# A change to a kernel

A Trainium2 kernel in raw Bass. Each change is traced through the code before it is run; then its result is given, and at the end why.

## The inputs

From the reference program:

~~~python
D_MODEL = 1024
BATCH = 1
SEQ = 1024
DEPTH = 1
DEC_BATCH = 8
DEC_SEQ = 1
PAST_LEN = 2048
PAGE_SIZE = 128
N_HEADS = 8
HEAD_DIM = 64
ATTN_WIDTH = N_HEADS * HEAD_DIM
IDX_HEADS = 4
IDX_DIM = 64
TOPK_MAX = 256
QUERY_BLOCK = 128
ROPE_THETA = 500000.0
ROPE_FRACTION = 4
CHUNK = 128
GMLP_GROUPS = 4
GMLP_WIDTH = D_MODEL // 2
N_GROUPS = 4
EXPERTS_PER_GROUP = 8
EXPERT_DIM = D_MODEL // 4
TOP_K_IN_GROUP = 2
LN_EPS = 1e-5
DEEPNORM_ALPHA = (2 * DEPTH) ** 0.25
DEEPNORM_BETA = (8 * DEPTH) ** -0.25
NEG_INF = -1e30
kernel_name = 'hybrid_dsa_gmlp_hmoe_decode_step'
~~~

The reference program's inputs, by name, type and shape:

~~~text
x_prompt: float32 [1, 1024, 1024]
x_sample: float32 [8, 1, 1024]
cache_k: float32 [160, 128, 8, 64]
cache_v: float32 [160, 128, 8, 64]
cache_kidx: float32 [160, 128, 64]
page_table: int32 [8, 16]
w_in: float32 [1024, 4932]
gate_bias: float32 [2, 1024]
ln_v_g: float32 [512]
ln_v_b: float32 [512]
w_spatial: float32 [4, 128, 128]
b_spatial: float32 [4, 128]
w_branch_a: float32 [512, 1024]
w_branch_b: float32 [512, 1024]
w_o: float32 [1024, 1024]
ln1_g: float32 [1024]
ln1_b: float32 [1024]
w_router_group: float32 [1024, 4]
b_router_group: float32 [4]
w_router_expert: float32 [4, 1024, 8]
b_router_expert: float32 [4, 8]
w_expert_gate: float32 [4, 8, 1024, 256]
w_expert_up: float32 [4, 8, 1024, 256]
w_expert_down: float32 [4, 8, 256, 1024]
ln2_g: float32 [1024]
ln2_b: float32 [1024]
~~~

## The kernel

This version passes the check below. Parts that the changes do not touch are left out, as marked.

~~~python
from contextlib import ExitStack
import numpy as np
import concourse.bass as bass
from concourse import mybir
F32 = mybir.dt.float32
BF16 = mybir.dt.bfloat16
I32 = mybir.dt.int32
U32 = mybir.dt.uint32
ALU = mybir.AluOpType
ACT = mybir.ActivationFunctionType
AX = mybir.AxisListType
P = 128
D = 1024
KC = D // P
SEQ = 1024
N_SAMPLE = 8
NT = SEQ // P
# ... lines 18 to 20 left out
HD = 64
AW = HEADS * HD
IDX_HEADS = 4
# ... lines 24 to 30 left out
GW = 512
# ... lines 32 to 40 left out
class Chain:
    def __init__(self, eng, sem, start=0):
        self.eng, self.sem, self.n = eng, sem, start
    def __call__(self, ins, wait=True):
        ins.then_inc(self.sem, 1)
# ... lines 46 to 51 stand in the diff
    FEW = 32
    with nc.cleanup_on_exit(), ExitStack() as ctx:
        def sb(name, shape, dt=F32):
            return ctx.enter_context(nc.sbuf_tensor(name, shape, dt))
# ... lines 56 to 62 stand in the diff
        qki = sb("qkiT", [P, 3, SEQ + N_SAMPLE])
        x_few = sb("x_few", [P, KC, FEW])
        z = [sb(f"z{j}", [P, ZW]) for j in range(2)]
# ... lines 66 to 71 left out
        table = sb("page_table", [1, N_SAMPLE * PAGES], I32)
        qi_diag = sb("qi_diag", [P, PAIRS * (BH + 2 * IDX_HEADS)])
        ki_own = sb("ki_own", [P, PAIRS])
        wi_rows = sb("wi_rows", [N_SAMPLE, N_SAMPLE, IDX_HEADS])
        wi_diag = sb("wi_diag", [BH, N_SAMPLE])
        ps = ctx.enter_context(nc.psum_tensor("ps_front", [P, 8, 512], F32))
        TURN, DOT = 2, 4
        FEW_BANK, WI_BANK = 6, 7
        cols = [(0, AW), (AW, 2 * AW), (IDX0, W_QKVI), (2 * AW, 3 * AW)]
        FIRST_BANKS = (0, 1, 4, 5)
        w_in = [sem(f"w_in{k}") for k in range(KC)]
        x_in = [sem(f"x_in{t}") for t in range(NT)]
        few_in, rest_in, const_in, table_in = sem("x_few_in"), sem("x_rest_in"), sem("const_in"), sem("table_in")
        lower_in, upper_in = ([sem(f"kidx_{half}_in{j}") for j in range(2)] for half in ("lower", "upper"))
        early_in = sem("w_uv_early_in")
        few_cleared = sem("few_cleared")
        acc_full = sem("acc_full")
        acc_read = sem("acc_read")
# ... lines 90 to 100 left out
        few_scored = sem("few_scored")
        few_read = sem("few_score_read")
# ... lines 103 to 108 stand in the diff
        TURN_FEW, PICK, TURN_WI, OWN_DOT, SCORE, LAST_SCORE = (1, 0), (1, 1), (1, 2), (4, 3), (5, 0), (5, 1)
        AFTER_FEW = 4
        def chunk_no(t, c):
            return 1 + 3 * t + c
        block = ctx.enter_context(nc.Block())
        def load_pages(eng, i, odd):
            with eng.Fori(0, PAGES) as n:
                page = eng.value_load(table[0:1, bass.ds(n + (odd * PAIRS + i) * PAGES, 1)],
                                      min_val=0, max_val=ins["kidx_pool"].shape[0] - 1)
                eng.dma_start(kidx[i % 2][odd * HD:(odd + 1) * HD, bass.ds(n * P, P)],
# ... lines 119 to 130 left out
        def _(sp):
            def load_x(t):
                sp.dma_start(x_all[:, :, t * P:(t + 1) * P], ins["x_tiles"][t]).then_inc(x_in[t], 16)
            sp.dma_start(x_few[:], ins["x_tiles"][NT, :, :, 0:FEW]).then_inc(few_in, 16)
# ... lines 135 to 145 left out
            sp.dma_start(x_all[:, :, SEQ:], ins["x_tiles"][NT, :, :, 0:N_SAMPLE]).then_inc(rest_in, 16)
            sp.wait_ge(table_in, 16)
            sp.wait_ge(roped, 1)
            sp.dma_start(outs["k_all"][SEQ:, :], zs[FEW:FEW + N_SAMPLE, :]).then_inc(few_out, 16)
            sp.dma_start(outs["kidx_all"][SEQ:, :],
                         zs[2 * FEW:2 * FEW + N_SAMPLE, IDX_HEADS * HD:(IDX_HEADS + 1) * HD]).then_inc(few_out, 16)
            sp.dma_start(outs["v_all"][SEQ:, :], zs[3 * FEW:3 * FEW + N_SAMPLE, :]).then_inc(few_out, 16)
            for t in range(NT):
# ... lines 154 to 157 left out
                sp.wait_ge(acc_read, AFTER_FEW + 5 * t + 5)
# ... lines 159 to 163 left out
                if t == NT - 2:
                    sp.wait_ge(few_scored, 5)
                    for k in range(KC // 2):
                        sp.dma_start(keep["w_uv"](k), ins["w_uv"][:, k, :]).then_inc(early_in, 16)
            sp.wait_ge(acc_full, 1 + 4 * NT)
            for k in range(KC // 2, KC):
                sp.dma_start(keep["w_uv"](k), ins["w_uv"][:, k, :]).then_inc(keep["w_uv_in"][k], 16)
            for j in range(2):
                sp.wait_ge(stored[j], 48 * NT // 2)
            sp.wait_ge(few_out, 48)
            sp.wait_ge(rest_in, 16)
            sp.wait_ge(early_in, 16 * KC // 2)
        @block.tensor
        def _(pe):
# ... lines 178 to 196 left out
            def make(t, g):
                if g == 0:
                    pe.wait_ge(x_in[t], 16)
                pe.wait_ge(acc_read, AFTER_FEW + 5 * (t - 1) + (4, 5, 6, 7)[g])
# ... lines 201 to 211 left out
            def turn(t):
                pe.wait_ge(roped, t + 2)
                for c, heads in enumerate((range(2 * HEADS, ROPE_HEADS + 1, 2), range(0, HEADS, 2), range(HEADS, 2 * HEADS, 2))):
                    no = chunk_no(t, c)
                    if no >= 2:
                        pe.wait_ge(turned_read, no - 1)
# ... lines 218 to 221 left out
            def pick():
                pe.wait_ge(turned_read, 1)
                pe.wait_ge(acc_read, AFTER_FEW + 4)
                for h, to in ((h, to) for h in range(IDX_HEADS) for to in (0, HD)):
                    half = (h % 2) * HD
# ... lines 227 to 233 left out
            def few_dot(i):
                if i == 0:
                    pe.wait_ge(diag_ready, 4)
                    pe.wait_ge(acc_read, AFTER_FEW + 5)
# ... lines 238 to 249 left out
            def few_score(c):
                pe.wait_ge(few_rectified, 5)
                bank, width = (DOT + c, 512) if c < 4 else (DOT, 1)
                nc.tensor.matmul(ps[0:N_SAMPLE, bank, 0:width], wi_diag[:], relu_s[:, c * 512:c * 512 + width],
                                 start=True, stop=True).then_inc(few_scored, 1)
            def score_dots(n):
                t, p = units[n]
# ... lines 257 to 261 left out
                for c in range(0, width, 512):
                    c1 = min(width, c + 512)
                    for e in range(2):
                        mm = nc.tensor.matmul(ps[:, DOT + 2 * e + c // 512, 0:c1 - c],
                                              qki[e * HD:(e + 1) * HD, p, t * P:(t + 1) * P],
# ... lines 267 to 272 stand in the diff
                    make(t, g)
                    if (t, g) == TURN_FEW:
# ... lines 275 to 291 left out
                    if (t, g) in unit_at:
                        score_dots(unit_at[t, g])
# ... lines 294 to 299 stand in the diff
                act.wait_ge(acc_full, 1)
                act.wait_ge(few_cleared, 1)
                wide = W_QKVI - IDX0
                nc.scalar.copy(zs[:, 0:wide], ps[:, FEW_BANK, 0:wide]).then_inc(acc_read, 1)
                for rows in (slice(0, 2 * FEW), slice(3 * FEW, 4 * FEW)):
                    nc.scalar.copy(zs[rows, wide:], ps[rows, FEW_BANK, wide:AW]).then_inc(acc_read, 1)
                act.wait_ge(picked, 1)
                nc.scalar.mul(wi[0:N_SAMPLE, TILES - 1, :], ps[0:N_SAMPLE, WI_BANK, 0:IDX_HEADS],
                              HD ** -0.5 * IDX_HEADS ** -0.5).then_inc(acc_read, 1)
            def read(t, g):
                bank = FIRST_BANKS[g] if t == 0 else g % 2
# ... lines 311 to 316 left out
                if g < 2:
                    nc.scalar.copy(z[t % 2][:, g * AW:(g + 1) * AW], ps[:, bank, :]).then_inc(acc_read, 1)
                elif g == 2:
                    nc.scalar.copy(z[t % 2][:, 2 * AW:ROPE_HEADS * HD],
                                   ps[:, bank, 0:W_QKVI - IDX0 - IDX_HEADS]).then_inc(acc_read, 1)
                    nc.scalar.mul(wi[:, t, :], ps[:, bank, W_QKVI - IDX0 - IDX_HEADS:W_QKVI - IDX0],
                                  HD ** -0.5 * IDX_HEADS ** -0.5).then_inc(acc_read, 1)
                else:
                    nc.scalar.copy(vb[t % 2][:], ps[:, bank, :]).then_inc(acc_read, 1)
# ... lines 326 to 334 left out
            def read_score(c, n):
                act.wait_ge(few_scored, n)
                bank, width = (DOT + c, 512) if c < 4 else (DOT, 1)
                nc.scalar.copy(score_s[:, c * 512:c * 512 + width], ps[0:N_SAMPLE, bank, 0:width]).then_inc(few_read, 1)
# ... lines 339 to 341 left out
            for t in range(NT):
                for g in range(4):
# ... lines 344 to 352 left out
                    if (t, g) == SCORE:
                        for n, c in enumerate((4, 1, 2, 3)):
                            read_score(c, n + 1)
                    if (t, g) == LAST_SCORE:
                        read_score(0, 5)
                    if (t, g) in unit_at:
# ... lines 359 to 364 stand in the diff
            def rotate(rows, heads, t):
                x1, x2 = heads[:, :, 0:ROT_HALF], heads[:, :, ROT_HALF:2 * ROT_HALF]
# ... lines 367 to 375 left out
            def rotate_few():
                dve.wait_ge(acc_read, 3)
                rotate(slice(0, 3 * FEW), zs[0:3 * FEW, :].rearrange("p (h d) -> p h d", d=HD), TILES - 1)
                own = zs[2 * FEW:3 * FEW, :]
                nc.vector.tensor_copy(own[:, (IDX_HEADS + 1) * HD:(IDX_HEADS + 2) * HD],
                                      own[:, IDX_HEADS * HD:(IDX_HEADS + 1) * HD]).then_inc(roped, 1)
            def rotate_tile(t):
                dve.wait_ge(acc_read, AFTER_FEW + 5 * t + 3)
# ... lines 384 to 386 left out
            def read_few_turned():
                dve.wait_ge(turned_full, 1)
                piece = ps[:, TURN, :].rearrange("p (n q) -> p n q", q=P)
                step(nc.vector.tensor_copy(qT[:, :, SEQ:], piece[:, :, 0:N_SAMPLE]), wait=False)
                nc.vector.tensor_copy(qki[:, :, SEQ:], piece[:, 0:3, 2 * FEW:2 * FEW + N_SAMPLE]).then_inc(turned_read, 1)
            def read_turned(t):
                for c, (to, n) in enumerate(((qki, 3), (qT, 4), (kT, 4))):
                    no = chunk_no(t, c)
                    dve.wait_ge(turned_full, no + 1)
                    nc.vector.tensor_copy(to[:, :, t * P:(t + 1) * P],
                                          ps[:, TURN + no % 2, 0:n * P].rearrange("p (n q) -> p n q", q=P)).then_inc(turned_read, 1)
            def make_diagonals():
                dve.wait_ge(picked, 2)
                for odd, q0 in enumerate((0, HD)):
                    to = qi_diag[q0:q0 + HD, :].rearrange("p (i s) -> p i s", s=BH + 2 * IDX_HEADS)
                    own = ps[q0:q0 + HD, WI_BANK, 0:BH].rearrange("p (h i two) -> p two i h", h=IDX_HEADS, two=2)
                    step(nc.vector.tensor_copy(to[:, :, odd * IDX_HEADS:(odd + 1) * IDX_HEADS], own[:, odd]), wait=False)
# ... lines 404 to 406 left out
                dve.wait_ge(acc_read, AFTER_FEW)
                nc.vector.tensor_tensor(wi_rows[:], ident[0:N_SAMPLE, 0:N_SAMPLE].unsqueeze(2).to_broadcast(spread),
                                        wi[0:N_SAMPLE, TILES - 1:TILES, :].to_broadcast(spread), ALU.mult).then_inc(diag_ready, 1)
            def read_wi():
                dve.wait_ge(wi_turned, 1)
                nc.vector.tensor_copy(wi_diag[:], ps[0:BH, FEW_BANK, 0:N_SAMPLE]).then_inc(diag_ready, 1)
            def sum_heads(n):
                t, p = units[n]
                dve.wait_ge(acc_read, AFTER_FEW + 5 * t + 4)
# ... lines 416 to 451 left out
def wait_alone(eng, sem, value, idle):
    eng.wait_ge(sem, value)
    eng.sem_inc(idle, 1)
def staggered(eng, n, stages, par=2, loop=True):
    deep = max(d for d, _ in stages)
    def at(s, j, runs):
# ... lines 458 to 460 left out
    whole = (n - deep) // par if loop else 0
# ... lines 462 to 470 left out
PIECES = [(n * PIECE, PIECE) for n in range(3)]
def choose_keys_and_gate(nc, ins, outs, keep, scratch):
    with nc.cleanup_on_exit(), ExitStack() as ctx:
        def sb(name, shape, dt=F32):
            return ctx.enter_context(nc.sbuf_tensor(name, shape, dt))
        def sem(name):
            return nc.alloc_semaphore(name)
        ident, score, score_s = keep["ident"], keep["score"], keep["score_s"]
        x_all, front, w_uv = keep["x_all"], keep["front"], keep["w_uv"]
# ... lines 480 to 489 left out
        vb = [sb(f"vb{j}", [P, GW]) for j in range(2)]
        stat = [sb(f"stat{j}", [P, 4]) for j in range(2)]
        minus_half = sb("minus_half", [P, 1])
        ln_v = sb("ln_v", [P, 2, GW])
# ... lines 494 to 497 left out
        N_SEARCH = NT - TOPK // P + 1
# ... lines 499 to 510 left out
        waste = spare.bitcast(BF16)
        counted = spare[0:N_SAMPLE, 0:PAST]
        hot = [spare[:, PAST * j:PAST * (1 + j)].bitcast(BF16).rearrange("p (g n) -> p g n", g=PAGES)
               for j in range(2)]
# ... lines 515 to 524 stand in the diff
        uv_read = sem("uv_read")
        act_step = sem("act_step")
        few_step = sem("few_step")
# ... lines 528 to 533 left out
        gm_turned = sem("gm_turned")
        gm_read = sem("gm_read")
        w_gate_in = [sem(f"w_gate_in{j}") for j in range(2)]
# ... lines 537 to 543 stand in the diff
        place_turned = sem("place_turned")
        hot_ready = sem("hot_ready")
        hot_used = sem("hot_used")
        idle = [sem(f"idle{n}") for n in range(3)]
        block = ctx.enter_context(nc.Block())
        N_CONST = 11
        @block.sync
        def _(sp):
            for to, name in ((w_sp[:], "w_spatial_t"), (ln_v[:, 0, :], "ln_v_g"), (ln_v[:, 1, :], "ln_v_b"),
# ... lines 553 to 555 left out
                src = ins[name]
                sp.dma_start(to, src.to_broadcast([P, src.shape[1]]) if src.shape[0] == 1 else src).then_inc(const_in, 16)
# ... lines 558 to 571 stand in the diff
                    sp.wait_ge(gates_full, blk * 9 + 9)
                    sp.dma_start(w_gate[j], ins["w_gate"][bass.ds(blk + 2, 1)]).then_inc(w_gate_in[j], 16)
            with sp.Fori(0, KC // 2 - 1) as i:
                for j in range(2):
                    store(i * 2 + j, j, False)
            for j in range(2):
# ... lines 578 to 601 stand in the diff
                if i == 1:
                    pe.wait_ge(masked, 1)
                pe.wait_ge(normed, i + 1)
                pe.wait_ge(biased, i * GROUPS)
                for g in range(GROUPS):
                    mm = nc.tensor.matmul(ps[:, MIX, g * P:(g + 1) * P], w_sp[:, g, :], vb[i % 2][:, g * P:(g + 1) * P],
                                          start=True, stop=True)
                mm.then_inc(mixed, 1)
            def turn(i):
                n = P if i else N_SAMPLE
                pe.wait_ge(gated, i + 1)
                if i >= 1:
                    pe.wait_ge(gm_read, i)
# ... lines 615 to 621 stand in the diff
                    mix(i - 1)
                    turn(i - 2)
            def last_mix(at, which):
# ... lines 625 to 644 stand in the diff
                                mm = nc.tensor.matmul(ps[:, SETS[at % 2][which], 0:n],
# ... lines 646 to 653 stand in the diff
            def turn_places():
                pe.wait_ge(placed, 1)
                for g in range(PAGES):
                    nc.tensor.transpose(ps[:, MIX, g * N_SAMPLE:(g + 1) * N_SAMPLE], score_s[:, g * P:(g + 1) * P],
# ... lines 658 to 667 stand in the diff
                            mm = nc.tensor.matmul(ps[:, TURN, b * 4 + half * 2:b * 4 + half * 2 + 2],
# ... lines 669 to 683 stand in the diff
                act.wait_ge(few_step, 5)
                nc.scalar.mul(stats[:, 1:2], stats[:, 0:1], -1.0 / GW).then_inc(few_step, 1)
                act.wait_ge(few_step, 6)
                nc.scalar.activation(squares, v, ACT.Square, bias=stats[:, 1:2], accum_out=stats[:, 2:3]).then_inc(few_step, 1)
                act.wait_ge(few_step, 7)
# ... lines 689 to 699 stand in the diff
                act.wait_ge(act_step, t * 3 + 1)
                nc.scalar.mul(stat[j][:, 1:2], stat[j][:, 0:1], -1.0 / GW).then_inc(act_step, 1)
# ... lines 702 to 704 left out
                nc.scalar.activation(ps[:, V, :], ps[:, V, :], ACT.Square, bias=stat[j][:, 1:2],
                                     accum_out=stat[j][:, 2:3]).then_inc(uv_read, 1)
                act.wait_ge(uv_read, t * 2 + 2)
                nc.scalar.mul(stat[j][:, 2:3], stat[j][:, 2:3], 1.0 / GW).then_inc(act_step, 1)
            def read_mix(i):
# ... lines 710 to 715 left out
                for g in range(GROUPS):
# ... lines 717 to 720 left out
                    else:
                        op = nc.scalar.activation(mixb[:, c], ps[:, MIX, c], ACT.Identity, bias=b_sp[:, 0, g:g + 1])
                    op.then_inc(biased, 1)
            def read_turned(i):
                act.wait_ge(gm_turned, i + 1)
                n, at = (P, (i - 1) * P) if i else (N_SAMPLE, SEQ)
                nc.scalar.copy(gmT[:, :, at:at + n],
                               ps[:, TURN, :].rearrange("p (g q) -> p g q", q=P)[:, :, 0:n]).then_inc(gm_read, 1)
# ... lines 729 to 736 left out
            with act.Fori(0, KC // 2) as i:
                for j in range(2):
# ... lines 739 to 746 stand in the diff
                                                          bias=gate_bias[:, which, bass.ds(i * 2 + j, 1)])
                            else:
                                op = nc.scalar.copy(to, src)
                            op.then_inc(gates_read, 1)
        @block.gpsimd
        def _(pool):
# ... lines 753 to 755 left out
            def normalise(i):
# ... lines 757 to 759 left out
                if i == 0:
                    pool.wait_ge(few_step, 8)
# ... lines 762 to 776 left out
            gate_u(LAST)
            with pool.Fori(0, KC // 2) as i:
# ... lines 779 to 785 stand in the diff
        @block.vector
        def _(dve):
            step = Chain(dve, taken)
            V = nc.vector
            mine = [score[t][:] for t in range(TOPK // P, NT)] + [score_s[:]]
            def column(tile, g, dt=F32):
                return tile[0:mine[g].shape[0], g:g + 1].bitcast(dt)
            def count_all(compare):
                at = 0
                for g, s in enumerate(mine):
                    n, width = s.shape
                    at += width
                    V.tensor_scalar(waste[0:n, at - width:at], s, column(bound, g), None, compare, ALU.add,
# ... lines 799 to 809 left out
            with dve.Fori(0, 31) as r:
                done = r * per_round + step.n
                count_all(ALU.is_ge)
                wait_alone(dve, taken, done + N_SEARCH, idle[0])
                V.tensor_scalar(reached[:], number[:], float(TOPK), -1.0, ALU.is_ge, ALU.mult).then_inc(taken, 1)
                wait_alone(dve, taken, done + (N_SEARCH + 1), idle[0])
                V.scalar_tensor_tensor(found_bits[:], reached[:], bit[:], found_bits[:],
                                       ALU.bitwise_and, ALU.bitwise_or).then_inc(taken, 1)
                wait_alone(dve, taken, done + (N_SEARCH + 2), idle[0])
                V.tensor_scalar(bit[:], bit[:], 1, None, ALU.logical_shift_right).then_inc(taken, 1)
                wait_alone(dve, taken, done + (N_SEARCH + 3), idle[0])
                V.scalar_tensor_tensor(bound[:].bitcast(I32), found_bits[:], bit[:], flip[:],
                                       ALU.bitwise_or, ALU.bitwise_xor).then_inc(taken, 1)
                wait_alone(dve, taken, done + (N_SEARCH + 4), idle[0])
# ... lines 824 to 863 left out
def attend(nc, ins, outs, keep, scratch):
    SCALE = HD ** -0.5
    PAIRS = HEADS // 2
    n_qh = N_SAMPLE * HEADS
    with nc.cleanup_on_exit(), ExitStack() as ctx:
        def sb(name, shape, dt=F32):
            return ctx.enter_context(nc.sbuf_tensor(name, shape, dt))
        def sem(name):
            return nc.alloc_semaphore(name)
        ident, qT, kT, v, attnT = (keep[n] for n in ("ident", "qT", "kT", "v", "attnT"))
# ... lines 874 to 891 left out
        ps = ctx.enter_context(nc.psum_tensor("ps_attn", [P, 8, 512], F32))
        TURN, OUT, SHARE = 4, 6, 7
# ... lines 894 to 911 left out
        order = list(reversed(range(NT)))
        units = [(t, hp) for t in order for hp in range(PAIRS)]
        N = len(units)
        LAST = N + 2
        narrow = order.index(3) * PAIRS
        query_at = {narrow + 2 + b: b for b in range(N_SAMPLE)}
        MAX_AT, EXP_AT, PROBS_AT, TURN_AT, WEIGH_AT = (max(query_at) + n for n in (1, 2, 3, 4, 5))
        chunks = [(n, e, c) for n, (t, hp) in enumerate(units) for c in range(0, t + 1, 4) for e in range(2)]
        chunk_of = {key: i for i, key in enumerate(chunks)}
        by = ["act" if c == 0 and (units[n][0] >= 4 or e == 0) else "dve" for n, e, c in chunks]
        copies = [by[:i + 1].count(by[i]) for i in range(len(chunks))]
        def pieces(n, c):
            return min(4, units[n][0] + 1 - c)
        def wait_copied(eng, i):
            eng.wait_ge(copied[by[i]], copies[i])
        def k_of(b, half):
# ... lines 928 to 936 stand in the diff
            sp.dma_start(keep["w_a"][:], ins["w_a"]).then_inc(w_a_in, 16)
            sp.wait_ge(w_a_in, 16)
        @block.gpsimd
        def _(pool):
            def gather(to, name, b, arrived):
                for half in range(2):
                    pool.indirect_dma_start(out=to(b, half), out_offset=None, in_=ins[name],
                                            in_offset=bass.IndirectOffsetOnAxis(ap=rows[:, 2 * b + half:2 * b + half + 1], axis=0)
                                            ).then_inc(arrived, 16)
            def gather_own(to, name, b, arrived):
# ... lines 947 to 952 stand in the diff
            pool.wait_ge(own_ready, 1)
            pool.wait_ge(k_in, 32 * N_SAMPLE)
# ... lines 955 to 965 left out
        def _(pe):
            def make_logits(n):
                t, hp = units[n]
# ... lines 969 to 990 left out
            def weigh(n):
                t, hp = units[n]
                if hp == 0 and n > 0:
                    pe.wait_ge(out_read, order.index(t))
# ... lines 995 to 1003 left out
            def spread_shares(t):
                at = order.index(t)
                pe.wait_ge(inverted, at + 1)
                if at >= 1:
                    pe.wait_ge(shares_in, at)
# ... lines 1009 to 1073 left out
        def copy_chunk(eng, copy, who, n, c):
            for e in range(2):
                i = chunk_of[n, e, c]
                if by[i] == who:
                    if n >= 2:
                        eng.wait_ge(weighted, n - 1)
                    eng.wait_ge(turned, i + 1)
                    wide = pieces(n, c) * P
                    copy(probsT[n % 2][:, e, c * P:c * P + wide],
                         ps[:, TURN + i % 2, 0:wide]).then_inc(copied[who], 1)
        @block.scalar
        def _(act):
            for s in range(LAST):
                if 0 <= s - 1 < N:
                    copy_chunk(act, nc.scalar.copy, "act", s - 1, 0)
                if s < N:
                    t, hp = units[s]
                    for e in range(2):
                        act.wait_ge(masked, 2 * s + e + 1)
                        if hp == 0 and e == 0 and s >= 2 * PAIRS:
                            act.wait_ge(spread, order.index(t) - 1)
# ... lines 1095 to 1102 left out
                if s >= 2 and units[s - 2][1] == PAIRS - 1:
                    at = order.index(units[s - 2][0])
                    act.wait_ge(spread, at + 1)
                    if at >= 1:
                        act.wait_ge(out_read, at)
                    nc.scalar.copy(shares[:], ps[:, SHARE, :]).then_inc(shares_in, 1)
            for g in range(2):
                act.wait_ge(s_out, g + 1)
                nc.scalar.copy(product[g][:], ps[:, 1 + 2 * g, :]).then_inc(s_copied, 1)
# ... lines 1112 to 1117 stand in the diff
            dve.wait_ge(own_in, 16)
            nc.vector.tensor_tensor(own_row[0:1, :], own_f[:], own_b[:], ALU.add).then_inc(own_ready, 1)
            dve.wait_ge(const_in, 16)
            def sample_logits(b):
# ... lines 1122 to 1124 left out
                for half in range(2):
                    step(nc.vector.tensor_tensor(product[half][:], k_of(b, half),
                                                 ps[:, 1 + 2 * (b % 2), :], ALU.mult))
                    last = nc.vector.tensor_reduce(lg[:, half, b * HEADS:(b + 1) * HEADS],
                                                   product[half][:].rearrange("p (h d) -> p h d", d=HD), AX.X, ALU.add)
                    if half == 0:
# ... lines 1131 to 1145 left out
            def share_out(t):
                dve.wait_ge(weighted, (order.index(t) + 1) * PAIRS)
                dve.wait_ge(shares_in, order.index(t) + 1)
# ... lines 1149 to 1151 left out
            for s in range(LAST):
                if s < N:
                    t, hp = units[s]
                    mask = masks[t][:] if t >= TOPK // P else first[:, t * P:t * P + (t + 1) * P]
                    for e in range(2):
                        banks = ps[:, 2 * e:2 * e + 2, :].rearrange("p b c -> p (b c)")[:, 0:(t + 1) * P]
                        dve.wait_ge(logits, 2 * s + e + 1)
                        if s >= 2:
                            dve.wait_ge(turned, chunk_of[s - 2, e, units[s - 2][0] // 4 * 4] + 1)
# ... lines 1161 to 1187 left out
N_EXPERTS = 32
# ... lines 1189 to 1196 left out
def merge_and_route(nc, ins, outs, keep, scratch):
    with nc.cleanup_on_exit(), ExitStack() as ctx:
        def sb(name, shape, dt=F32):
            return ctx.enter_context(nc.sbuf_tensor(name, shape, dt))
        def sem(name):
            return nc.alloc_semaphore(name)
# ... lines 1203 to 1232 left out
        ps = ctx.enter_context(nc.psum_tensor("ps_merge", [P, 8, 512], F32))
# ... lines 1234 to 1256 left out
        units = [(blk, p) for p in range(len(PIECES)) for blk in range(KC)]
        tiles = [TILES - 1] + list(range(NT))
        FEW = 32
# ... lines 1260 to 1263 left out
        def _(sp):
            def load_gates(n):
                blk, p = units[n]
                c0, width = PIECES[p]
                for which, name in ((0, "gate_a"), (1, "merged_b")):
                    sp.dma_start(gates[n % 3][:, which, 0:width],
                                 scratch[name][blk, :, c0:c0 + width]).then_inc(gates_in[n % 3], 16)
# ... lines 1271 to 1322 left out
        def _(pe):
# ... lines 1324 to 1367 left out
            def rank(i):
                pe.wait_ge(picked, i + 1)
                to = ps[:, 3 + i % 2, 0:N_EXPERTS]
# ... lines 1371 to 1401 left out
        def _(dve):
# ... lines 1403 to 1406 left out
            for n, (blk, p) in enumerate(units):
                c0, width = PIECES[p]
                to = mergedT[:, blk, c0:c0 + width]
# ... lines 1410 to 1486 left out
def experts(nc, ins, outs, keep, scratch, chunk, loaded, tag):
    with nc.cleanup_on_exit(), ExitStack() as ctx:
        def sb(name, shape, dt=F32):
            return ctx.enter_context(nc.sbuf_tensor(f"{tag}_{name}", shape, dt))
        def sem(name):
            return nc.alloc_semaphore(f"{tag}_{name}")
# ... lines 1493 to 1502 left out
        ps = ctx.enter_context(nc.psum_tensor(f"{tag}_ps_experts", [P, 8, 512], F32))
# ... lines 1504 to 1687 left out
class Finish:
    def __init__(self, nc, outs, keep, scratch, sb, tag, ps, z):
        HALF = P // 2
        def sem(name):
            return nc.alloc_semaphore(f"{tag}_{name}")
# ... lines 1693 to 1786 left out
        V = nc.vector
        def vector_spread(dve):
# ... lines 1789 to 1793 left out
            for j in range(2):
                own, other = slice(j * HALF, (j + 1) * HALF), slice((1 - j) * HALF, (2 - j) * HALF)
                step(V.tensor_copy(mover[own, :, j], weights[own, j, 0:NT]), wait=False)
                step(V.tensor_copy(mover[other, :, j], ps[other, SWAP, SWAP0:SWAP0 + NT]))
            V.tensor_tensor(spread, both[:].unsqueeze(1).unsqueeze(1).to_broadcast([P, NT, 2, HALF]),
                            mover[:].unsqueeze(3).to_broadcast([P, NT, 2, HALF]), ALU.mult).then_inc(spread_ready, 1)
# ... lines 1800 to 1835 left out
def finish_again(nc, outs, keep, scratch):
    with nc.cleanup_on_exit(), ExitStack() as ctx:
        def sb(name, shape, dt=F32):
            return ctx.enter_context(nc.sbuf_tensor(f"again_{name}", shape, dt))
        ps = ctx.enter_context(nc.psum_tensor("ps_again", [P, 8, 512], F32))
# ... lines 1841 to 1872 left out
def build(nc, ins, outs, scratch):
    with ExitStack() as whole:
        def sb(name, shape, dt=F32, side="left", ctx=whole):
            return ctx.enter_context(nc.sbuf_tensor(name, shape, dt, side=side))
        keep = {"ident": sb("ident", [P, P])}
        with ExitStack() as mixer:
            early = sb("early", [P, 2 * PAST], ctx=mixer)
            keep["early"], keep["v"] = early, early[:].rearrange("p (t n) -> p t n", n=AW)
            for name, shape, dt in (("wi", [P, TILES, IDX_HEADS], F32), ("own_taken", [1, N_SAMPLE], F32),
                                    ("rows", [P, 2 * N_SAMPLE], U32), ("qT", [P, AW // P, SEQ + N_SAMPLE], F32),
                                    ("kT", [P, AW // P, SEQ + N_SAMPLE], F32)):
                keep[name] = sb(name, shape, dt, ctx=mixer)
            keep["score"] = [None] * (TOPK // P) + [sb(f"score{t}", [P, (t + 1) * P], ctx=mixer)
                                                    for t in range(TOPK // P, NT)]
            keep["score_s"] = sb("score_s", [N_SAMPLE, PAST + 1], ctx=mixer)
            with nc.sbuf_tensor("x_all", [P, KC, SEQ + N_SAMPLE], F32, side="right") as keep["x_all"], \
                    nc.sbuf_tensor("front", [P, KC * W_QKVI], F32) as front:
                keep["front"] = front
                keep["w_uv_in"] = [whole.enter_context(nc.semaphore(f"w_uv_in{k}")) for k in range(KC)]
                def w_uv(k):
# ... lines 1893 to 1898 stand in the diff
            keep["w_a"] = sb("w_a", [P, AW // P, D], side="right")
            attend(nc, ins, outs, keep, scratch)
        keep["w_gate_up"] = [sb(f"w_gate_up{j}", [P, KC, 2 * F], side="right") for j in range(W_AHEAD)]
        keep["w_down"] = [sb(f"w_down{j}", [P, F // P, D], side="right") for j in range(W_AHEAD)]
        keep["w_in"] = [whole.enter_context(nc.semaphore(f"w_in_expert{j}")) for j in range(W_BUFS)]
# ... lines 1904 to 1910 left out
        keep["f_const_in"] = whole.enter_context(nc.semaphore("f_const_in"))
# ... lines 1912 to 1914 left out
        experts(nc, ins, outs, keep, scratch, 0, loaded=W_AHEAD, tag="main")
# ... lines 1916 to 1920 left out
def layout(inp):
# ... lines 1922 to 1965 left out
    tile, half, q = number // P, number % P // (P // 2), number % (P // 2)
# ... lines 1967 to 1993 left out
~~~

## The check

Each version is built for the chip and then run in the instruction-level simulator with its race detector on. The run must end, and the outputs must be finite and agree with the reference within bounds. A version can fail by a data race, a semaphore race, a deadlock, NaN or inf, wrong values, a read of memory that it has not written, or a refusal by the build. The simulator fills memory that was never written with NaN and refuses most reads of bytes that still belong to an earlier tile.

## Change 1, to the kernel above

~~~diff
--- before.py
+++ after.py
@@ -46,6 +46,7 @@
         self.n = self.n + 1
         if wait:
             self.eng.wait_ge(self.sem, self.n)
+FEW_UV_BANK, QUARTER = 0, GW // 2
 def project_and_score(nc, ins, outs, keep):
     BH = N_SAMPLE * IDX_HEADS
     PAIRS = N_SAMPLE // 2
@@ -56,7 +57,7 @@
         def sem(name):
             return nc.alloc_semaphore(name)
         ident, wi, score, score_s, x_all, early = (keep[n] for n in ("ident", "wi", "score", "score_s", "x_all", "early"))
-        qT, kT = keep["qT"], keep["kT"]
+        qT, kT, w_uv, w_uv_in = (keep[n] for n in ("qT", "kT", "w_uv", "w_uv_in"))
         w = keep["front"][:, 0:KC * W_QKVI].rearrange("p (k n) -> p k n", k=KC)
         kidx = [early[:, j * PAST:(j + 1) * PAST] for j in range(2)]
         relu_s = early[0:BH, 0:PAST + 1]
@@ -103,6 +104,7 @@
         dots = sem("dots")
         rectified = sem("rectified")
         summed = sem("heads_summed")
+        few_uv_full = sem("few_uv_full")
         units = [(t, p) for t in range(TOPK // P, NT) for p in range(IDX_HEADS // 2)]
         unit_at = {(5 + (n + 2) // 4, (n + 2) % 4): n for n in range(len(units) - 2)}
         dots_at = {(1, 3): 0, (2, 2): 1, (3, 2): 2, (4, 2): 3}
@@ -267,6 +269,18 @@
                                               qki[e * HD:(e + 1) * HD, 2, c:c1], start=True, stop=True)
                         if c1 == width:
                             mm.then_inc(dots, 1)
+            def make_few_uv(ks):
+                for k in ks:
+                    if k == 0:
+                        pe.wait_ge(early_in, 16 * KC // 2)
+                        pe.wait_ge(acc_read, AFTER_FEW + 5 * (NT - 1) + 4)
+                    if k >= KC // 2:
+                        pe.wait_ge(w_uv_in[k], 16)
+                    for g in range(4):
+                        mm = nc.tensor.matmul(ps[g * FEW:g * FEW + N_SAMPLE, FEW_UV_BANK, 0:QUARTER], x_few[:, k, 0:N_SAMPLE],
+                                              w_uv(k)[:, g * QUARTER:(g + 1) * QUARTER], start=(k == 0), stop=(k == KC - 1))
+                if ks[-1] == KC - 1:
+                    mm.then_inc(few_uv_full, 1)
             first_tiles()
             for t in range(1, NT):
                 for g in range(4):
@@ -294,6 +308,7 @@
             turn(NT - 1)
             for n in range(len(units) - 2, len(units)):
                 score_dots(n)
+                make_few_uv(range(0, KC // 2) if n < len(units) - 1 else range(KC // 2, KC))
         @block.scalar
         def _(act):
             def read_first():
@@ -359,6 +374,7 @@
                         rectify(unit_at[t, g])
             for n in range(len(units) - 2, len(units)):
                 rectify(n)
+            act.wait_ge(few_uv_full, 1)
         @block.vector
         def _(dve):
             step = Chain(dve, dve_step)
@@ -515,10 +531,12 @@
         found = sb("found", [P, 2 * N_SAMPLE, 2])
         rows_f = sb("rows_f", [P, 2 * N_SAMPLE])
         ps = ctx.enter_context(nc.psum_tensor("ps_gate", [P, 8, 512], F32))
-        U, V, MIX, TURN = 0, 1, 2, 3
-        FEW_BANK, FEW_SQUARES, FEW, QUARTER = 4, 5, 32, GW // 2
+        U, V, MIX, TURN = (6, FEW_UV_BANK), 1, 2, 3
+        FEW_SQUARES, FEW = 5, 32
         LAST = TILES - 1
         SETS = ((4, 5, 6), (7, 0, 1))
+        def products(at):
+            return (1, 2, 0) if at == 5 else (0, 1, 2)
         const_in = sem("c_const_in")
         w_uv_in, v_in = keep["w_uv_in"], sem("v_back_in")
         uv_full = sem("uv_full")
@@ -537,7 +555,7 @@
         gates_full = sem("gates_full")
         gates_read = sem("gates_read")
         multiplied = sem("multiplied")
-        made_out = [sem(f"made_out{j}") for j in range(2)]
+        made_out = keep["made_out"]
         chunk_out = sem("chunk_out")
         taken = sem("taken")
         placed = sem("placed")
@@ -558,14 +576,16 @@
             sp.dma_start(w_gate[0], ins["w_gate"][0]).then_inc(w_gate_in[0], 16)
             sp.wait_ge(normed, 1)
             sp.dma_start(outs["chunk_v"], vb[0][0:N_SAMPLE, :]).then_inc(chunk_out, 16)
-            sp.wait_ge(uv_full, 1 + NT * 2)
+            sp.wait_ge(uv_full, NT * 2)
             sp.dma_start(w_gate[1], ins["w_gate"][1]).then_inc(w_gate_in[1], 16)
             sp.dma_start(keep["v"][:], outs["v_all"][0:SEQ, :].rearrange("(t p) n -> p t n", p=P)).then_inc(v_in, 16)
             def store(blk, j, last):
                 for p, (c0, n) in enumerate(PIECES):
                     at = j * 3 + p
                     sp.wait_ge(multiplied, (blk - j) * 3 + at + 1)
-                    for which, name in ((0, "gate_a"), (1, "merged_b")):
+                    for which, name in ((1, "merged_b"), (0, "gate_a")):
+                        if at == 5 and which == 0:
+                            sp.wait_ge(gates_read, (blk - j) * 9 + at * 3 + 9)
                         sp.dma_start(scratch[name][bass.ds(blk, 1), :, c0:c0 + n],
                                      made[at % 2][:, which, 0:n]).then_inc(made_out[at % 2], 16)
                 if not last:
@@ -578,24 +598,18 @@
                 store(KC - 2 + j, j, True)
             sp.wait_ge(chunk_out, 16)
             sp.wait_ge(v_in, 16)
-            for j in range(2):
-                sp.wait_ge(made_out[j], 32 * KC * 3 // 2)
         @block.tensor
         def _(pe):
-            def make_few():
-                for k in range(KC):
-                    if k >= KC // 2:
-                        pe.wait_ge(w_uv_in[k], 16)
-                    for g in range(4):
-                        mm = nc.tensor.matmul(ps[g * FEW:g * FEW + N_SAMPLE, FEW_BANK, 0:QUARTER], x_all[:, k, SEQ:SEQ + N_SAMPLE],
-                                              w_uv(k)[:, g * QUARTER:(g + 1) * QUARTER], start=(k == 0), stop=(k == KC - 1))
-                mm.then_inc(uv_full, 1)
             def make_uv(t):
-                for b in (U, V):
-                    if t >= 1:
-                        pe.wait_ge(uv_read, 2 * t - 1 + b)
+                if t == 1:
+                    pe.wait_ge(few_step, 4)
+                if t >= 2:
+                    pe.wait_ge(uv_read, 2 * t - 3)
+                for half, bank in enumerate((U[t % 2], V)):
+                    if half and t >= 1:
+                        pe.wait_ge(uv_read, 2 * t)
                     for k in range(KC):
-                        mm = nc.tensor.matmul(ps[:, b, :], x_all[:, k, t * P:(t + 1) * P], w_uv(k)[:, b * GW:(b + 1) * GW],
+                        mm = nc.tensor.matmul(ps[:, bank, :], x_all[:, k, t * P:(t + 1) * P], w_uv(k)[:, half * GW:(half + 1) * GW],
                                               start=(k == 0), stop=(k == KC - 1))
                     mm.then_inc(uv_full, 1)
             def mix(i):
@@ -615,7 +629,6 @@
                 for g in range(GROUPS):
                     mm = nc.tensor.transpose(ps[:, TURN, g * P:g * P + n], u[i % 2][0:n, g * P:(g + 1) * P], ident[0:n, 0:n])
                 mm.then_inc(gm_turned, 1)
-            make_few()
             for i in range(1, TILES):
                 make_uv(i - 1)
                 if i >= 2:
@@ -625,20 +638,21 @@
                 if (at, which) == (0, 2):
                     turn(LAST - 1)
                     mix(LAST)
+                    pe.wait_ge(uv_read, 2 * NT - 2)
                 if (at, which) == (1, 0):
                     turn(LAST)
                     pe.wait_ge(uv_read, 2 * NT)
                 if (at, which) == (2, 2):
                     pe.wait_ge(gm_read, TILES)
-            def make_gates(i, ahead=None, between=None):
+            def make_gates(i, ahead=None):
                 for j in range(2):
                     pe.wait_ge(w_gate_in[j], i * 16 + 16)
                     for p, (c0, n) in enumerate(PIECES):
                         at = j * 3 + p
-                        for which in range(3):
+                        for which in products(at):
                             if ahead:
                                 ahead(at, which)
-                            pe.wait_ge(gates_read, i * 18 + at * 3 + which + 1)
+                            pe.wait_ge(gates_read, i * 18 + at * 3 + products((at + 4) % 6).index(which) + 1)
                             chunks = KC if which < 2 else GROUPS
                             right = x_all if which < 2 else gmT
                             for k in range(chunks):
@@ -646,8 +660,6 @@
                                                       w_gate[j][:, which * KC + k, :], right[:, k, c0:c0 + n],
                                                       start=(k == 0), stop=(k == chunks - 1))
                             mm.then_inc(gates_full, 1)
-                        if between:
-                            between(at)
             make_gates(0, ahead=last_mix)
             with pe.Fori(1, KC // 2 - 1) as i:
                 make_gates(i)
@@ -658,10 +670,12 @@
                                         ident[0:N_SAMPLE, 0:N_SAMPLE])
                 nc.tensor.transpose(ps[0:1, MIX, 256:256 + N_SAMPLE], score_s[:, PAST:PAST + 1],
                                     ident[0:N_SAMPLE, 0:N_SAMPLE]).then_inc(place_turned, 1)
-            def find_rows(at):
-                if at == 1:
+            seek_at = {(3, 0): 0, (3, 1): 1, (3, 2): 2, (4, 1): 3, (4, 2): 4, (5, 1): 5, (5, 2): 6, (5, 0): 7}
+            def find_rows(at, which):
+                if (at, which) == (2, 1):
                     turn_places()
-                for b in ((), (), (0, 1), (2, 3), (4, 5), (6, 7))[at]:
+                if (at, which) in seek_at:
+                    b = seek_at[at, which]
                     pe.wait_ge(hot_ready, b + 1)
                     for half in range(2):
                         for g in range(PAGES):
@@ -669,15 +683,14 @@
                                                   hot[b % 2][:, g, half * P:(half + 1) * P],
                                                   ids[:, b, g, :], start=(g == 0), stop=(g == PAGES - 1))
                     mm.then_inc(hot_used, 1)
-            make_gates(KC // 2 - 1, between=find_rows)
+            make_gates(KC // 2 - 1, ahead=find_rows)
         @block.scalar
         def _(act):
             act.sem_inc(gates_read, 6)
             def read_few():
-                act.wait_ge(uv_full, 1)
                 for g, to in enumerate((u[0], u[0], vb[0], vb[0])):
                     c = slice(g % 2 * QUARTER, (g % 2 + 1) * QUARTER)
-                    nc.scalar.copy(to[0:N_SAMPLE, c], ps[g * FEW:g * FEW + N_SAMPLE, FEW_BANK, 0:QUARTER]).then_inc(few_step, 1)
+                    nc.scalar.copy(to[0:N_SAMPLE, c], ps[g * FEW:g * FEW + N_SAMPLE, FEW_UV_BANK, 0:QUARTER]).then_inc(few_step, 1)
                 squares, stats, v = ps[0:N_SAMPLE, FEW_SQUARES, :], stat[0][0:N_SAMPLE, :], vb[0][0:N_SAMPLE, :]
                 act.wait_ge(few_step, 4)
                 nc.scalar.activation(squares, v, ACT.Copy, accum_out=stats[:, 0:1]).then_inc(few_step, 1)
@@ -689,11 +702,11 @@
                 nc.scalar.mul(stats[:, 2:3], stats[:, 2:3], 1.0 / GW).then_inc(few_step, 1)
             def read_uv(i):
                 t, j = i - 1, i % 2
-                act.wait_ge(uv_full, 2 * t + 2)
+                act.wait_ge(uv_full, 2 * t + 1)
                 if i >= 2:
                     act.wait_ge(gm_turned, i - 1)
-                nc.scalar.copy(u[j][:], ps[:, U, :]).then_inc(uv_read, 1)
-                act.wait_ge(uv_full, 2 * t + 3)
+                nc.scalar.copy(u[j][:], ps[:, U[t % 2], :]).then_inc(uv_read, 1)
+                act.wait_ge(uv_full, 2 * t + 2)
                 if i == 2:
                     act.wait_ge(chunk_out, 16)
                 nc.scalar.activation(vb[j][:], ps[:, V, :], ACT.Copy, accum_out=stat[j][:, 0:1]).then_inc(act_step, 1)
@@ -739,8 +752,8 @@
                     for p, (c0, n) in enumerate(PIECES):
                         at = j * 3 + p
                         act.wait_ge(made_out[at % 2], i * 96 + at // 2 * 32)
-                        for which in range(3):
-                            wait_alone(act, gates_full, i * 18 + at * 3 + which + 1, idle[1])
+                        for no, which in enumerate(products(at)):
+                            wait_alone(act, gates_full, i * 18 + at * 3 + no + 1, idle[1])
                             src, to = ps[:, SETS[at % 2][which], 0:n], made[at % 2][:, which, 0:n]
                             if which < 2:
                                 op = nc.scalar.activation(to, src, ACT.Sigmoid,
@@ -779,7 +792,7 @@
                 for j in range(2):
                     for p, (c0, n) in enumerate(PIECES):
                         at = j * 3 + p
-                        pool.wait_ge(gates_read, i * 18 + at * 3 + 9)
+                        pool.wait_ge(gates_read, i * 18 + at * 3 + (8 if at == 5 else 9))
                         m = made[at % 2]
                         nc.gpsimd.tensor_tensor(m[:, 1, 0:n], m[:, 1, 0:n], m[:, 2, 0:n],
                                                 ALU.mult).then_inc(multiplied, 1)
@@ -928,9 +941,13 @@
             return k_half[b // (N_SAMPLE // 2)][:, 2 * (b % (N_SAMPLE // 2)) + half, :]
         def v_of(b, half):
             return v_sel[:, 2 * b + half, :]
+        def wait_for_gates_stored(eng):
+            for j in range(2):
+                eng.wait_ge(keep["made_out"][j], 32 * KC * 3 // 2)
         block = ctx.enter_context(nc.Block())
         @block.sync
         def _(sp):
+            wait_for_gates_stored(sp)
             sp.dma_start(first[:], ins["first_masks"]).then_inc(const_in, 16)
             sp.dma_start(own_b[:], ins["rank"][:, 0:N_SAMPLE]).then_inc(own_in, 16)
             sp.wait_ge(lg_ready, N_SAMPLE // 2)
@@ -947,6 +964,7 @@
                 pool.indirect_dma_start(out=to(b, 0)[0:2, :], out_offset=None, in_=outs[name],
                                         in_offset=bass.IndirectOffsetOnAxis(ap=own_row[:, b:b + 1], axis=0),
                                         bounds_check=SEQ + N_SAMPLE - 1, oob_is_err=False).then_inc(arrived, 16)
+            wait_for_gates_stored(pool)
             for b in range(N_SAMPLE):
                 pool.wait_ge(masked, 2 * b + 1)
                 gather(k_of, "cache_k", b, k_in)
@@ -1112,6 +1130,7 @@
         @block.vector
         def _(dve):
             step = Chain(dve, dve_step)
+            wait_for_gates_stored(dve)
             step(nc.vector.memset(own_row[:], 1 << 20))
             step(nc.vector.tensor_scalar(own_f[:], own_taken[:], -float(1 << 20), float((1 << 20) + SEQ - 1), ALU.mult, ALU.add))
             step(nc.vector.memset(probT_s[:, :, n_qh:], 0.0), wait=False)
@@ -1893,6 +1912,7 @@
                     home = early if k < KC // 2 else front
                     return home[:, k % (KC // 2) * 2 * GW:(k % (KC // 2) + 1) * 2 * GW]
                 keep["w_uv"] = w_uv
+                keep["made_out"] = [whole.enter_context(nc.semaphore(f"made_out{j}")) for j in range(2)]
                 project_and_score(nc, ins, outs, keep)
                 choose_keys_and_gate(nc, ins, outs, keep, scratch)
             keep["attnT"] = sb("attnT", [P, AW // P, SEQ + N_SAMPLE], side="right")
~~~

### Trace

1. The hunks in order.
- New constants `FEW_UV_BANK` = 0, `QUARTER` = 256; `w_uv`, `w_uv_in` taken from `keep`; new semaphore `few_uv_full`.
- `make_few_uv` on PE in phase 1: reads `x_few`, `w_uv(k)`, writes `ps[g*32:g*32+8, 0, 0:256]`; called after each of the last two `score_dots`.
- ACT ends phase 1 with `wait_ge(few_uv_full, 1)`.
- Phase 2: `U` = (6, 0), `products(at)`, `made_out` from `keep`.
- SP: `uv_full` count 16, store order swapped, extra `gates_read` wait at `at == 5`, final `made_out` waits removed.
- PE: `make_few` removed, new `make_uv` waits, `uv_read` wait in `last_mix`, new `gates_read` formula, `find_rows` moved to `ahead`.
- ACT: `read_few` loses its `uv_full` wait and reads bank 0; `read_uv` counts shift; gate order follows `products`.
- Pool: wait 8 at `at == 5`.
- `attend`: SP, Pool and DVE wait on `made_out`; `build` allocates it.

2. `make_few_uv`, operands. `early_in` must reach 16*8//2 = 64; four DMAs give 64, the full count. For k = 4..7, `w_uv_in[k]` gets 16 from SP after `acc_full` ≥ 33, which PE produces in the `make` loop before these calls, so no cycle forms. `x_few` is loaded under `few_in`; the PE wait on it is in left-out lines. Outputs start at partitions 0, 32, 64, 96, one quadrant each. The Trainium skill, "PSUM — Partial Sum Buffer", states that `first_mm` clears bits per bank and quadrant and that groups in different quadrants are independent, so four `start=(k == 0)` matmuls do not disturb each other.

3. Is bank 0 free at k = 0? The wait is `acc_read` ≥ 4 + 35 + 4 = 43. `read(7, g)` increments give 40, 41, then 42 and 43 for g = 2 on bank `g % 2` = 0. Increment 44 is g = 3 on bank 1. Both readers of bank 0 are covered. The `score_dots` between the two halves writes banks `DOT + 2*e + c//512` = 4..7, so the open group in bank 0 survives.

4. `read_few` reads `ps[..., FEW_UV_BANK, 0:QUARTER]` where `ps` is now `ps_gate`. Who writes those bytes under that name? Nobody: `make_few_uv` wrote them through `ps_front`, which is released when phase 1's `ExitStack` closes. Both tensors are [128, 8, 512] fp32, 16 KiB per partition, the whole PSUM, so the addresses coincide and the data is physically there. Order is given by `act.wait_ge(few_uv_full, 1)`, earlier on the same ACT queue. Ownership is the fault: the first copy in `read_few` has no wait before it, and the bytes were last written under the earlier tensor. The first write to bank 0 of `ps_gate` is `make_uv(1)`, held by `few_step` ≥ 4, that is after these four copies. The simulator refuses most reads of bytes that still belong to an earlier tile, and this read is of such bytes on every schedule.

5. `make_uv` and `read_uv`. `uv_full` gives 2t+1 for U and 2t+2 for V; ACT waits exactly those; the total 16 matches SP. `uv_read` gives 2t+1 after the U copy and 2t+2 after the Square on V. For t = 2, bank 6 needs U of tile 0: 2*2−3 = 1. For t = 7, bank 0 needs tile 5: 11. V at t = 7 waits 14, the Square of tile 6. For t = 0, banks 6 and 1 are written with no wait; the last phase-1 reader of bank 6 is ordered only by the end of the block, whose behaviour is not printed.

6. `last_mix`. At (0, 2) bank `SETS[0][2]` = 6 was last read as U of tile 6, increment 13; the wait is 14. At (1, 0) the wait of 16 precedes banks 7, 0, 1 and covers U and V of tile 7. Closed by those two lines.

7. The `gates_read` formula. The semaphore starts at 6, so the read at position `no` of piece `at` yields i*18 + at*3 + no + 7. PE at `at` needs the read of piece at−2: value i*18 + at*3 + no + 1, with `no` taken in `products((at+4)%6)`. At i = 1, at = 1, which = 0, bank 7: the earlier piece is 5 with order (1, 2, 0), index 2, wait 18+3+3 = 24; that read yields 15+2+7 = 24. At at = 5, which = 1: index 1 in piece 3, wait i*18+17, and the read yields 9+1+7 = 17. `gates_full` and ACT both follow `products(at)`, so the counts agree.

8. Pool at at = 5 waits i*18+23 = 15+1+7, the second read; which 1 and 2 are both written by then. ACT's third write goes to `made[1][:, 0]`, a slice Pool does not touch. SP stores `gate_a` after (blk−j)*9+24; for blk = 7, j = 1 that is 54+24 = 78 = 6+72, the final value. Each store still adds 32, so ACT's `i*96 + at//2*32` holds.

9. `find_rows`. `seek_at` covers b = 0..7 in issue order, since piece 5 runs 1, 2, 0. `turn_places` at (2, 1) precedes b = 0 at (3, 0). The producers of `placed`, `hot_ready` and the readers of `hot_used` are left out.

10. `made_out` in `attend`. The count is 32*8*3//2 = 384: 24 pieces use 12 stores per slot, 12*32 = 384. The semaphores live in `whole`, so they outlast phase 2. Stores may now be in flight when phase 2 ends and `front`, which holds `made`, is freed. SP, Pool and DVE wait before their first writes. ACT's writes follow `masked` or other phase-3 semaphores, whose producers are partly left out. The later `load_gates` on SP comes after SP's wait. No fault shows in the printed lines.

11. Weighing. The counts of steps 3 and 5 to 10 close, apart from left-out lines. Step 4 holds the one fault that follows from printed code: ACT's first engine instruction of phase 2 reads `ps_gate` bank 0, never written under that tensor. It is met before any gate or `attend` code and does not depend on timing. A race from the unwaited stores of step 10 is only possible and comes later. The forecast is a refused read of bytes belonging to `ps_front`.

Verdict before the run: it reads memory that it has not written, or goes out of bounds (chance of passing: 25 in 100).

### Result

The version read memory that it had not written, or went out of bounds.

~~~text
RuntimeError: Attempt to read data for psum tensor ps_gate (id: 2) accessed memory that's potentially conflicting with
  - ps_front (line 78, 
~~~

## Trying a fix

Step 4 found this: `ps_gate` (id: 2) is what `read_few` reads, and `ps_front` is the tensor through which `make_few_uv` wrote bank 0. The message is cut after "line 78". A repair must give both phases one PSUM tensor that outlives phase 1.

~~~diff
--- before.py
+++ after.py
@@ -76,5 +76,5 @@
         wi_rows = sb("wi_rows", [N_SAMPLE, N_SAMPLE, IDX_HEADS])
         wi_diag = sb("wi_diag", [BH, N_SAMPLE])
-        ps = ctx.enter_context(nc.psum_tensor("ps_front", [P, 8, 512], F32))
+        ps = keep["ps"]
         TURN, DOT = 2, 4
         FEW_BANK, WI_BANK = 6, 7
@@ -531,5 +531,5 @@
         found = sb("found", [P, 2 * N_SAMPLE, 2])
         rows_f = sb("rows_f", [P, 2 * N_SAMPLE])
-        ps = ctx.enter_context(nc.psum_tensor("ps_gate", [P, 8, 512], F32))
+        ps = keep["ps"]
         U, V, MIX, TURN = (6, FEW_UV_BANK), 1, 2, 3
         FEW_SQUARES, FEW = 5, 32
@@ -1906,5 +1906,6 @@
             keep["score_s"] = sb("score_s", [N_SAMPLE, PAST + 1], ctx=mixer)
             with nc.sbuf_tensor("x_all", [P, KC, SEQ + N_SAMPLE], F32, side="right") as keep["x_all"], \
-                    nc.sbuf_tensor("front", [P, KC * W_QKVI], F32) as front:
+                    nc.sbuf_tensor("front", [P, KC * W_QKVI], F32) as front, \
+                    nc.psum_tensor("ps_front_gate", [P, 8, 512], F32) as keep["ps"]:
                 keep["front"] = front
                 keep["w_uv_in"] = [whole.enter_context(nc.semaphore(f"w_uv_in{k}")) for k in range(KC)]
~~~

Bank 0 stays in one live tensor from `make_few_uv` to `read_few`, and `few_step` at 4 still holds back its overwrite at t = 1. The tensor takes all 8 banks, as each old one did, and is freed before `attend` allocates its own. The remaining risk is a fault that the refusal hid: the gate stores left in flight at the end of phase 2, or the reordered products. Their printed counts close, so a pass is likelier. Chance of passing: 77 in 100.

The patched version passed the check.

The run confirms that one PSUM tensor over both phases ends the refusal, and that nothing behind it fails this check; the patched version was not run on a chip. The patch removes the fault of ownership, adds no wait and gives up no part of the change. It changes no instruction and no wait, and the shared tensor fills all of PSUM as each old one did, so the program does the same work at the same addresses: the patch only quiets the check. "A repair must give both phases one PSUM tensor" is too strong: copying the products to SBUF in phase 1 would also avoid the refused read.

## Why change 1 failed

The deciding rule comes from the check's description and the message: most reads through one tensor of bytes that still belong to an earlier one are refused, this copy among them, even where the addresses coincide and a semaphore orders the read. Before the change, `make_few` wrote the products through the same tensor that `read_few` reads, and `act.wait_ge(uv_full, 1)` ordered the copies after it. On a chip (not run) the failing version likely reads the right data, since both tensors fill PSUM and `act.wait_ge(few_uv_full, 1)` precedes the copies on the ACT queue; only the checker objects.

The trace in hindsight. Step 4 decided it by asking who writes bank 0 under the name `ps_gate` before `read_few`. Its order of events holds, and so does the wait in step 3 that frees bank 0. Step 11 is right that the fault does not depend on timing, since `make_uv(1)` cannot write bank 0 before the four copies; its claim that the copy is ACT's first engine instruction of phase 2 rests on the left-out lines that call `read_few`, and the message names no instruction. Steps 2, 5, 9 and 10 rested in part on left-out lines. The patched version leaves the lines that those steps examine as they are, and SP's final `made_out` waits in phase 2 stay removed, so the possible race of step 10 and the unwaited writes at t = 0 in step 5 raise no objection in the simulator; that says nothing about the chip.

To carry over. When a change moves a producer into an earlier phase and leaves its reader in a later one, check that the reader reads through the tensor, in PSUM or in SBUF, under which the bytes were written, and that this tensor stays live across the boundary; otherwise the producer's phase can first copy the data into a tensor that does. A correct semaphore and equal addresses do not satisfy the simulator's ownership check.
